# A change to a kernel

A Trainium2 kernel in raw Bass. Each change is traced through the code before it is run; then its result is given, and at the end why.

## The inputs

From the reference program:

~~~python
D_MODEL = 2048
BATCH = 1
SEQ = 256
DEPTH = 2
CTX_LEN = 256
GRID_W = 64
D_MIX = D_MODEL
D_CONV = D_MIX // 2
D_RET = D_MIX - D_CONV
RET_HEADS = 8
RET_HEAD_DIM = D_RET // RET_HEADS
CONV_WIDTH = 3
CHUNK = 128
D_IN = 4 * D_CONV + 4 * D_RET
ROPE_BASE = 10000.0
RET_DECAY_OFFSET = 5.0
EPS = 1e-6
DEPTH_2 = 1
HEAD_DIM = 128
MIX_WIDTH = D_MODEL
N_HEADS_TOTAL = MIX_WIDTH // HEAD_DIM
N_HEADS_SB = N_HEADS_TOTAL // 2
N_HEADS_DIL = N_HEADS_TOTAL - N_HEADS_SB
SB_WIDTH = N_HEADS_SB * HEAD_DIM
DIL_WIDTH = N_HEADS_DIL * HEAD_DIM
IN_WIDTH = 3 * (SB_WIDTH + DIL_WIDTH)
IN_SPLITS = (SB_WIDTH, 2 * SB_WIDTH, 3 * SB_WIDTH, 3 * SB_WIDTH + DIL_WIDTH, 3 * SB_WIDTH + 2 * DIL_WIDTH)
D_FF = -(-8 * D_MODEL // (3 * 256)) * 256
PLI_DIM = 256
BLOCK = 128
DIL_GROUPS = ((128, 1), (512, 4), (2048, 16))
NUM_BUCKETS = 32
MAX_DISTANCE = 2048
RMS_EPS = 1e-6
_first_inputs = second_inputs
_narrow_inputs = second_inputs
_drawn_inputs = setup_inputs
def setup_inputs(seed=0):
    out = dict(first_inputs(seed))
    for name, value in second_inputs(seed + 1).items():
        if name != "x":
            out[name + "_2"] = value
    return out
def setup_inputs(seed=0):
    import zlib
    import numpy as np
    out = dict(_drawn_inputs(seed))
    spreads = {}
    factors = {}
    for name, (base, spread) in spreads.items():
        noise = np.random.default_rng([zlib.crc32(name.encode()), seed]).standard_normal(out[name].shape)
        drawn = base * np.exp(spread * noise) if base else spread * noise
        out[name] = jnp.asarray(drawn.astype(out[name].dtype))
    for name, factor in factors.items():
        out[name] = (out[name] * factor).astype(out[name].dtype)
    return out
~~~

## The kernel

This version passes the check below. Parts that the changes do not touch are left out, as marked.

~~~python
import numpy as np
import concourse.bass as bass
import concourse.mybir as mybir
from contextlib import ExitStack, contextmanager
P = 128
D = 2048
KT = D // P
TOK = 256
HALF = 1024
HEADS = 8
FF = 5632
FKT = FF // P
EPS = 1e-6
SLOTS = 4
LEAD = 3
SIDE_SLOTS = 2
# ... lines 17 to 24 left out
BASE, SHAPE = {}, {}
# ... lines 26 to 75 left out
    earlier = (key < q).astype(np.float32).reshape(P, 512)
    earlier = np.concatenate([earlier[:, 0:256], earlier[:, 384:512]], 1)
# ... lines 78 to 131 left out
def build(nc, a, out):
# ... lines 133 to 139 left out
    with top:
        X = sb(top, "X", [P, 4 * D])
# ... lines 142 to 157 left out
        first = ExitStack()
# ... lines 159 to 220 left out
        h_hi = sb(block2, "h_hi", [P, KT * 256], F32R)
        h_lo = sb(block2, "h_lo", [P, KT * 256], F32R)
# ... lines 223 to 225 left out
        f_hi = sb(ffn, "f_hi", [P, FKT * 256], F32R)
        f_lo = sb(ffn, "f_lo", [P, FKT * 256], F32R)
# ... lines 228 to 241 left out
        main = [top.enter_context(nc.psum_tensor(f"main{i}", [P, 512], F32)) for i in range(4)]
        aux = [top.enter_context(nc.psum_tensor(f"aux{i}", [P, 512], F32)) for i in range(4)]
        S = {}
# ... lines 245 to 250 left out
        hi_split, lo_split = sem("hi_split"), sem("lo_split")
        eaten = sem("eaten")
        a_in = [sem(f"a_in{i}") for i in range(2)]
        x_cols = [sem(f"x_cols{i}") for i in range(4)]
        free_a, free_d = sem("free_a"), sem("free_d")
        for n in ("side_col half_a half_d side_used side_sum side_T loads_c loads_p act_chain dve_chain pool_chain "
                  "consts lgx lgd cx cz csplit a_hi_split a_lo_split a_eaten sq_done sq_used x_scaled md_c md_T md_d mg_s mg_d mg_w mg_in mg1_in norm_sum norm_root norm_rstd xs_a xs_d tmp_a tmp_d "
                  "wide_in xT_ready h_hi_ready h_ready cv_y cv_q cv_done cf_s cf_q cf_r y_scaled "
# ... lines 259 to 265 stand in the diff
        amat = lambda n: maskd[:, 768 + ATTN_MATS.index(n) * P:768 + (ATTN_MATS.index(n) + 1) * P]
        wd = lambda n: wide[:, WIDE.index(n) * 512:(WIDE.index(n) + 1) * 512]
        wd3 = lambda n: wd(n).rearrange("p (b q) -> p b q", b=2)
        col = lambda n, j=0: cols[:, ds(COLS[n] + j, 1)]
        colv = lambda n, w: cols[:, COLS[n]:COLS[n] + w]
        x3 = X[:, :].rearrange("p (t d) -> p t d", t=4)
        rr = X[:, 2 * D:4 * D].rearrange("p (t d) -> p t d", t=2)
        y_of = [X[:, :].rearrange("p (k n) -> p k n", n=512),
                X[:, 2 * D:4 * D].rearrange("p (k n) -> p k n", n=256)]
        tokens = [4, 2]
        by_act = {"in0_conv", "in0_ret", "in1_conv", "in1_ret", "sb", "dil", "out2", "ffn_down", "gate"}
        done_a, done_d, na, nd = {}, {}, 1, 1
        for name, c, per, w in PHASES:
            done_a[name], done_d[name] = na, nd
# ... lines 280 to 290 left out
        def chunk_end(name, c):
            if name == "in0_conv":
                return BASE[name] + c * SHAPE[name][1]
            return BASE[name] + (c + 1) * SHAPE[name][1]
        xs4 = [qk[:].rearrange("p t n -> p (t n)"), qT[:], kT[:], dtmp[:]]
        def conv_bank(L, par, i):
            return (main[i], 0) if L == 0 else (main[2 * par + i % 2], 256 * (i // 2))
        def conv_psum(L, par, i):
            bank, c0 = conv_bank(L, par, i)
            return bank[:, c0:c0 + tokens[L] * P]
# ... lines 301 to 307 left out
        def prep_index(n):
            return {1: 2, 3: 3, 5: 4, 7: 5}[n]
        def norm_groups(k):
            return {0: (0, 1), 2: (2,), 4: (3,)}.get(k, ())
        def norm_bank(T, kg, kk):
            if T == 4:
                return aux[kk], 0
            return aux[2 * (kg % 2) + kk // 2], 256 * (kk % 2)
        out_head = [{0: ["r0"], 1: ["r1", "c"], 2: ["r2", "r3"], 3: ["r4", "r5", "g"], 4: ["r6"], 5: ["r7"], 6: ["s"], 7: []},
                    {0: ["r0"], 1: ["r1"], 2: ["r2", "r3"], 3: ["r4"], 4: ["r5", "r6"], 5: ["r7"], 6: ["s"], 7: []}]
        def run_out_head(L, k, ret, split, side, gate):
            for what in out_head[L][k]:
                if what[0] == "r":
                    ret(int(what[1]))
                elif what == "s":
                    split(7)
                elif what == "c":
# ... lines 325 to 336 left out
        def last_head(front, back, split, k):
# ... lines 338 to 359 left out
        def _(sp):
# ... lines 361 to 403 left out
            for c in range(4):
                for t in range(2):
                    sp.wait_ge(s["gt_x"], 2 * c + t + 1)
                    sp.dma_start(out[t * P:(t + 1) * P, c * 512:(c + 1) * 512], x3[:, t, c * 512:(c + 1) * 512]).then_inc(s["stored"], 16)
            sp.wait_ge(s["stored"], 128)
        @block.gpsimd
        def _(pool):
# ... lines 411 to 471 left out
            pool.wait_ge(s["fin_x"], 8)
            pool.dma_start(mixrow[:], a["rows"][1, :].partition_broadcast(P)).then_inc(s["mix_in"], 16)
            pool.wait_ge(s["eaten"], chunk_end("ffn_up", 21))
            pool.dma_start(frow[:], a["rows"][2, :].partition_broadcast(P)).then_inc(s["fr_in"], 16)
            pool.wait_ge(s["eaten"], chunk_end("ffn_down", 2) + 13)
            pool.dma_start(ptok[:], a["pT"]).then_inc(s["pt_in"], 16)
        @block.scalar
        def _(act):
# ... lines 480 to 483 left out
            def split(p, slot, w=1024):
                if isinstance(p, int) and p >= PIECES:
                    return
                act.wait_ge(raw_in[slot], 16 * ((p - slot) // SLOTS) + 16 if isinstance(p, int) else 4 * (p - slot) + 16)
                if not (isinstance(p, int) and p < SLOTS):
                    act.wait_ge(eaten, p - SLOTS + 1)
                A(w_hi[:, slot, 0:w], raw[:, slot, 0:w], ACT.Copy).then_inc(hi_split, 1)
# ... lines 491 to 515 left out
            def side_columns(chunk):
# ... lines 517 to 519 left out
                for v in range(vectors):
                    bank = aux[side_bank[chunk]] if vectors == 1 else aux[2 + v]
                    for j in range(4):
                        ins = A(side_junk, bank[:, j * P:(j + 1) * P], ACT.Copy, accum_out=side_cols[:, v, j:j + 1])
# ... lines 524 to 543 left out
            def norm_xs(m, kg):
                if kg > 0:
                    act.wait_ge(s["xT_ready"], m - 8)
# ... lines 547 to 549 left out
            def norm_step(n, L, A_cols, B_cols, kg):
                m = 8 + kg
                if kg == 0:
                    act.wait_ge(s["norm_rstd"], n + 1)
                    norm_xs(m, 0)
                    act.wait_ge(s["consts"], 5)
                act.wait_ge(s["xT_ready"], m - 7)
                act.wait_ge(s["h_ready"], m)
                for kk in range(2):
                    for b in range(2):
                        ins = A(u[:, kk, b * 256:(b + 1) * 256], aux[kk][:, b * 256:(b + 1) * 256], ACT.Identity,
                                scale=A_cols(b, 4 * kg + kk), bias=B_cols(b, 4 * kg + kk))
                ins.then_inc(s["tmp_a"], 1)
                if kg < 3:
                    norm_xs(m + 1, kg + 1)
                act.wait_ge(s["tmp_a"], m + 1)
                act.wait_ge(s["tmp_d"], m + 1)
                A(act_hi[:, kg * 2048:(kg + 1) * 2048], u[:].rearrange("p t n -> p (t n)"), ACT.Copy).then_inc(s["h_hi_ready"], 1)
            a_layer = lambda b, kt: mod_a[:, b, kt:kt + 1]
            b_layer = lambda b, kt: (modT[:, b, kt:kt + 1] if L == 0 else sideT[:, b, 16 + kt:17 + kt])
            xf = [qT, kT]
            def mix_group(kg, k):
                if k == 2:
                    act.wait_ge(s["x_grp"], kg + 1)
# ... lines 574 to 577 left out
                    ins.then_inc(s["fin_sq"], 1)
                if k == 4:
                    act.wait_ge(s["xT_ready"], 5 + kg)
                    for kk in range(4):
                        kt = 4 * kg + kk
                        bank, c0 = norm_bank(2, kg, kk)
                        ins = A(mix_hi[:, kt * 256:(kt + 1) * 256], bank[:, c0:c0 + 256], ACT.Copy, scale=mix_a[:, kt:kt + 1])
                    ins.then_inc(s["h_hi_ready"], 1)
            def prepare(n, A_cols, k, groups=None):
# ... lines 587 to 596 stand in the diff
                    act.wait_ge(s["x_grp"], 4 * j + kg + 1)
                    for t in range(2):
                        ch.link(A(xs2[:, t, :], x3[:, t, kg * 512:(kg + 1) * 512], ACT.Square, accum_out=ssq[:, t, kg:kg + 1]))
                if k == 5:
                    act.sem_inc(s["pre_sq"], 1)
                if k == 6:
                    norm_root(n, 2)
            def conv(L, e, par, k):
                W = tokens[L] * P
                if k == 0:
                    act.wait_ge(eaten, chunk_end(f"in{L}_conv", e))
                    act.wait_ge(s["cv_done"], 8 * L + e + 1)
                    A(qT[:, 0:W], conv_psum(L, par, 0), ACT.Copy).then_inc(s["half_a"], 1)
                    A(scores[:, 1024:1536][:, 0:W], conv_psum(L, par, 2), ACT.Silu).then_inc(free_a, 1)
# ... lines 611 to 613 left out
            def ret(L, e, k):
                T = tokens[L]
                if k == 0:
                    act.wait_ge(s["rt_y"], 8 * L + e + 1)
                    for t in range(0, 4, 2):
                        act.wait_ge(s["bank_done"], banks[f"in{L}_ret"] + 3 * e + t + 1)
                        lo, n = (128, 256) if t >= T else (0, 512)
                        ins = A(u[:, t, lo:lo + n], main[t][:, lo:lo + n], ACT.Copy)
                        if t == 0:
                            ins.then_inc(s["half_a"], 1)
                    ins.then_inc(free_a, 1)
                if k == 1:
                    act.wait_ge(free_d, done_d[f"in{L}_ret"] + e + 1)
                    act.wait_ge(free_a, done_a[f"in{L}_ret"] + e + 1)
# ... lines 628 to 647 left out
            def branch(j, L):
                W = tokens[L] * P
                if j < 7:
                    act.wait_ge(eaten, BASE[f"in{L}_ret"] + 57 + (j if L == 0 else j // 2))
# ... lines 652 to 658 left out
            def out_layer(L, e, k):
# ... lines 660 to 665 left out
                if k == 2:
                    act.sem_inc(s["out_sq"], 1)
            def early_heads(j):
                act.wait_ge(s["a_y"], 2 * j + 3)
                A(o_hi[:, ds(512 * j, 512)], X[:, ds(2 * D + 512 * j, 512)], ACT.Copy).then_inc(s["p_hi_ready"], 1)
            def front(name, e, par, k):
                n = e + (8 if name == "dil" else 0)
                if k == 0:
                    act.wait_ge(s["norm_rstd"], 4)
                    act.wait_ge(s["bank0_done"], n + 1)
                    A(u2s[:, par, 0, :], main[2 * par][:, 0:384], ACT.Copy, scale=scale_h[:, 0:1]).then_inc(free_a, 1)
# ... lines 677 to 686 left out
                elif k == 4:
                    act.wait_ge(s["d_L"], e + 1)
                    ch.link(A(t2[:, 0:256], t1[:, 0:256], ACT.Exp, bias=rmax[:, 0:1], accum_out=rsums[:, par, 0:1]))
                    ch.link(A(t2[:, 256:384], t1[:, 256:384], ACT.Exp, bias=rmax[:, 1:2], accum_out=rsums[:, par, 1:2]))
                    act.sem_inc(s["d_p"], 1)
            def back(name, e, par, k):
# ... lines 693 to 696 left out
                if k == 4:
                    act.wait_ge(s["a_o"], n + 1)
                    if name == "dil":
                        act.wait_ge(s["d_r"], e + 1)
                    for t in range(2):
                        sc = rsums[:, par, t:t + 1] if name == "dil" else 1.0
                        ch.link(A(hjunk[:], aux[3][:, t * P:(t + 1) * P], ACT.Square, scale=sc, accum_out=hsq[:, t:t + 1]))
                    A(hroot[:], hsq[:], ACT.Sqrt, bias=col("eps"), scale=1.0 / P).then_inc(s["a_sq"], 1)
            def plain_out(name, e, par, k):
                if k == 0:
                    act.wait_ge(free_a, done_a[name] + e)
                    act.wait_ge(eaten, chunk_end(name, e))
                    for t in range(2):
                        pause()
                        to = (maskd[:, 0:512] if t == 0 else qkT[:]) if name == "out2" else xs2[:, t, :]
                        ins = A(to, main[2 * par + t][:, :], ACT.Square, accum_out=ssq[:, t, ds(e, 1)])
                    ins.then_inc(free_a, 1)
            def ffn_up(e, par, k):
                if k == 0:
                    act.wait_ge(s["f_g"], e + 1)
                    A(fs, fs, ACT.Silu).then_inc(s["f_s"], 1)
                if k == 2:
                    act.wait_ge(s["f_p"], e + 1)
                    pause()
                    A(f_hi[:, ds(e * 512, 512)], ff, ACT.Copy).then_inc(s["f_hi"], 1)
            def gate(e, par, k):
                if k == 0:
                    act.wait_ge(s["norm_rstd"], 8)
                    act.wait_ge(eaten, chunk_end("gate", e))
                    if e > 0:
                        act.wait_ge(s["gt_x"], 2 * e)
                    for t in range(2):
                        ins = A(sig[:, t, :], main[2 * par + t][:, :], ACT.Sigmoid, scale=scale_h[:, t:t + 1])
                    ins.then_inc(free_a, 1)
            def first_affine(kg, half):
                n = 2 * kg + half
                kt = 2 * n
                act.wait_ge(s["consts"], kg + 1)
                act.wait_ge(s["x_scaled"], kt + 1)
                if n > 1:
                    act.wait_ge(s["h_ready"], n - 1)
                for b in range(2):
                    ins = A(u[:, 2 * half, b * 256:(b + 1) * 256], X[:, kt * 512 + b * 256:kt * 512 + (b + 1) * 256], ACT.Identity,
                            scale=mod_a[:, b, kt:kt + 1], bias=modT[:, b, kt:kt + 1])
                ins.then_inc(s["tmp_a"], 1)
            def first_high(kg, half):
# ... lines 743 to 745 left out
                A(act_hi[:, n * 1024:(n + 1) * 1024], u[:, 2 * half:2 * half + 2, :].rearrange("p t n -> p (t n)"), ACT.Copy).then_inc(s["h_hi_ready"], 1)
            def mod_copy(i):
                act.wait_ge(eaten, 8 * i + 8)
# ... lines 749 to 753 left out
            act.sem_inc(free_a, 1)
# ... lines 755 to 761 left out
            for p in range(LEAD):
                split(p, p)
            for q in range(LAST - LEAD):
# ... lines 765 to 779 left out
                split(q + LEAD, (q + LEAD) % SLOTS)
# ... lines 781 to 845 left out
            def proj_out(k):
                act.wait_ge(eaten, BASE["proj"] + k + 1)
# ... lines 848 to 854 left out
            first = BASE["proj"] + LEAD
# ... lines 856 to 868 left out
        def _(dve):
            ch = Chain(dve, s["dve_chain"])
            V = nc.vector
            def split(p, slot, w=1024):
                if isinstance(p, int) and p >= PIECES:
                    return
                dve.wait_ge(hi_split, p + 1)
                V.tensor_tensor(out=w_lo[:, slot, 0:w], in0=raw[:, slot, 0:w], in1=w_hi[:, slot, 0:w].bitcast(F32), op=ALU.subtract).then_inc(lo_split, 1)
            def phase(name, head, epi, last=False):
                chunks, per, _ = SHAPE[name]
                base = BASE[name]
                def body(c, cs, step):
                    for k in range(per):
                        step(k)
                        last = name == "in0_ret" and isinstance(c, int) and c == 7
# ... lines 884 to 914 left out
            def side_piece(chunk, k):
# ... lines 916 to 921 left out
                for j in range(2):
                    for v in range(vectors):
                        to = side_acc[:, chunk % 2 if vectors == 1 else v, :]
                        w, cs = side_raw[:, k % SIDE_SLOTS, j * 512:(j + 1) * 512], cvec[:, 4 * k + 2 * j + v:4 * k + 2 * j + v + 1]
                        if k == 0 and j == 0:
                            ins = V.tensor_scalar(out=to, in0=w, scalar1=cs, scalar2=None, op0=ALU.mult)
                        else:
                            ins = V.scalar_tensor_tensor(out=to, in0=w, scalar=cs, in1=to, op0=ALU.mult, op1=ALU.add)
# ... lines 930 to 946 left out
            def layer_step(L, A_cols, B_cols, kg):
# ... lines 948 to 950 left out
                dve.wait_ge(s["xT_ready"], m - 7)
                for kk in range(2, 4):
                    for b in range(2):
                        ins = V.tensor_scalar(out=u[:, kk, b * 256:(b + 1) * 256], in0=aux[kk][:, b * 256:(b + 1) * 256],
                                              scalar1=A_cols(b, 4 * kg + kk), scalar2=B_cols(b, 4 * kg + kk), op0=ALU.mult, op1=ALU.add)
# ... lines 956 to 959 left out
                dve.wait_ge(s["h_hi_ready"], m + 1)
                cs = slice(kg * 2048, (kg + 1) * 2048)
                V.tensor_tensor(out=act_lo[:, cs], in0=u[:].rearrange("p t n -> p (t n)"), in1=act_hi[:, cs].bitcast(F32), op=ALU.subtract).then_inc(s["h_ready"], 1)
                dve.wait_ge(s["h_ready"], m + 1)
            def norm_step(n, T, tmp, hi, lo, A_cols, B_cols, kg):
                m = 4 * prep_index(n) + kg
                dve.wait_ge(s["xT_ready"], m - 7)
                dve.wait_ge(s["h_hi_ready"], m + 1)
                for kk in range(4):
                    kt = 4 * kg + kk
                    bank, c0 = norm_bank(T, kg, kk)
                    for b in range(T // 2):
                        src = bank[:, c0 + b * 256:c0 + b * 256 + 256]
                        sl = slice(kt * T * P + b * 256, kt * T * P + b * 256 + 256)
                        if B_cols:
                            ch.link(V.tensor_scalar(out=tmp[:, b * 256:b * 256 + 256], in0=src, scalar1=A_cols(b, kt), scalar2=B_cols(b, kt), op0=ALU.mult, op1=ALU.add))
                            ins = V.tensor_tensor(out=lo[:, sl], in0=tmp[:, b * 256:b * 256 + 256], in1=hi[:, sl].bitcast(F32), op=ALU.subtract)
                        else:
                            ins = V.scalar_tensor_tensor(out=lo[:, sl], in0=src, scalar=A_cols(b, kt), in1=hi[:, sl].bitcast(F32), op0=ALU.mult, op1=ALU.subtract)
                        if kk < 3 or b < T // 2 - 1:
                            ch.link(ins)
                ins.then_inc(s["h_ready"], 1)
                dve.wait_ge(s["h_ready"], m + 1)
            a_layer = lambda b, kt: mod_a[:, b, kt:kt + 1]
            b_layer = lambda b, kt: (modT[:, b, kt:kt + 1] if L == 0 else sideT[:, b, 16 + kt:17 + kt])
            xf = [qT, kT]
            def mix_group(kg, k):
                if k == 1:
                    if kg == 0:
                        dve.wait_ge(s["gate_row"], 16)
                    else:
                        dve.wait_ge(s["fin_sq"], kg)
                    cs = slice(kg * 512, (kg + 1) * 512)
                    for t in range(2):
                        ins = V.tensor_tensor(out=xf[t][:], in0=x3[:, t, cs], in1=gates[:, 1, cs], op=ALU.mult)
                    ins.then_inc(s["x_grp"], 1)
                if k == 5:
                    norm_step(3, 2, None, mix_hi, mix_lo, lambda b, kt: mix_a[:, kt:kt + 1], None, kg)
            def early_heads(j):
                dve.wait_ge(s["p_hi_ready"], 17 + j)
                V.tensor_tensor(out=o_lo[:, ds(512 * j, 512)], in0=X[:, ds(2 * D + 512 * j, 512)], in1=o_hi[:, ds(512 * j, 512)].bitcast(F32),
# ... lines 1001 to 1009 stand in the diff
                    split(first, first % SLOTS)
                    x_group(1)
                    low(0)
                    split(first + 1, (first + 1) % SLOTS)
                    x_group(2)
                    low(1)
                    split(first + 2, (first + 2) % SLOTS)
                    x_group(3)
                    split(first + 3, (first + 3) % SLOTS)
                elif k == 0:
# ... lines 1020 to 1029 left out
                if k == 6:
                    dve.wait_ge(s["pre_sq"], prep_index(n) - 3)
                    norm_sum(n, 2, scale_h)
            def conv(L, e, par, k):
# ... lines 1034 to 1037 left out
                if k == 0:
                    dve.wait_ge(eaten, chunk_end(f"in{L}_conv", e))
# ... lines 1040 to 1049 left out
                if k == 4:
# ... lines 1051 to 1053 left out
                    dve.wait_ge(free_a, done_a[f"in{L}_conv"] + e + 1)
# ... lines 1055 to 1060 left out
            def ret(L, e, k):
# ... lines 1062 to 1064 left out
                if k == 0:
                    for t in (1, 3):
                        if t == 1:
                            dve.wait_ge(s["bank_done"], banks[f"in{L}_ret"] + 3 * e + 2)
                        else:
                            dve.wait_ge(eaten, chunk_end(f"in{L}_ret", e))
                        lo, w = (128, 256) if t >= T else (0, 512)
                        ins = V.tensor_copy(out=u[:, t, lo:lo + w], in_=main[t][:, lo:lo + w])
# ... lines 1073 to 1076 left out
                    dve.wait_ge(free_a, done_a[f"in{L}_ret"] + e + 1)
                    ch.link(V.tensor_tensor(out=qk[:], in0=u[:, 0:2, 0:256], in1=wd3("cos"), op=ALU.mult))
                    halves = lambda ap: ap.rearrange("p t (a h f) -> p t a h f", a=4, h=2)
                    src, dst, sn = halves(u[:, 0:2, 0:256]), halves(rot), halves(wd3("sin"))
# ... lines 1081 to 1122 left out
            def split_step(n, hi, lo, src, W, k):
                dve.wait_ge(s["p_hi_ready"], 8 * n + k + 1)
                V.tensor_tensor(out=lo[:, 2 * k * W:2 * (k + 1) * W], in0=src(k), in1=hi[:, 2 * k * W:2 * (k + 1) * W].bitcast(F32), op=ALU.subtract).then_inc(s["p_lo_ready"], 1)
# ... lines 1126 to 1130 left out
            def out_layer(L, e, par, k):
                T = tokens[L]
                if k == 0:
                    if L == 1:
                        dve.wait_ge(eaten, chunk_end(f"out{L}", e))
                    dve.wait_ge(s["mg_in"] if L == 0 else s["mg1_in"], 32 if L == 0 else 16)
                    for t in range(T):
                        gt = gates[:, t // 2, ds(512 * e, 512)]
                        if L == 0:
                            dve.wait_ge(s["bank_done"] if t < 3 else eaten, banks["out0"] + 3 * e + t + 1 if t < 3 else chunk_end("out0", e))
                        ins = V.tensor_tensor(out=u[:, t, :], in0=main[(2 * par if L else 0) + t][:, :], in1=gt, op=ALU.mult)
# ... lines 1142 to 1150 left out
            def front(name, e, par, k):
                n = e + (8 if name == "dil" else 0)
                if k == 0:
                    dve.wait_ge(eaten, chunk_end(name, e))
                    V.tensor_scalar(out=u2s[:, par, 1, :], in0=main[2 * par + 1][:, 0:384], scalar1=scale_h[:, 1:2], scalar2=None, op0=ALU.mult).then_inc(free_d, 1)
                if name == "sb":
                    neg = maskd[:, 0:384]
                    if k == 4:
# ... lines 1159 to 1164 left out
                        ch.link(V.scalar_tensor_tensor(out=t3[:], in0=aux[1][:, 0:384], scalar=P ** -0.5, in1=t2[:], op0=ALU.mult, op1=ALU.subtract))
                else:
                    if k == 3:
# ... lines 1168 to 1173 left out
                        V.tensor_reduce(out=rmax[:, 1:2], in_=t1[:, 256:384], axis=AX.X, op=ALU.max, negate=True).then_inc(s["d_L"], 1)
                    if k == 6:
                        dve.wait_ge(s["d_pT"], e + 1)
                        V.tensor_copy(out=aT[:, 0:384], in_=aux[2][:, 0:384]).then_inc(s["a_aT"], 1)
                        dve.wait_ge(s["d_p"], e + 1)
                        V.reciprocal(out=rsums[:, par, :], in_=rsums[:, par, :]).then_inc(s["d_r"], 1)
                        dve.wait_ge(s["d_r"], e + 1)
            def back(name, e, par, k):
# ... lines 1182 to 1188 left out
                if k == 5:
                    dve.wait_ge(s["a_sq"], n + 1)
                    ch.link(V.reciprocal(out=hr[:], in_=hroot[:]))
                    if name == "dil":
                        ch.link(V.tensor_tensor(out=hr[:], in0=hr[:], in1=rsums[:, par, :], op=ALU.mult))
                    for t in range(2):
                        ins = V.tensor_scalar(out=on[:, t, :], in0=aux[3][:, t * P:(t + 1) * P], scalar1=hr[:, t:t + 1], scalar2=None, op0=ALU.mult)
                    ins.then_inc(s["a_n"], 1)
                if k == 7:
                    dve.wait_ge(s["a_yT"], n + 1)
                    V.tensor_scalar(out=y_of[1][:, ds(n, 1), :].rearrange("p a n -> p (a n)"), in0=aux[0][:, 0:256], scalar1=col("head", n), scalar2=None,
                                    op0=ALU.mult).then_inc(s["a_y"], 1)
# ... lines 1201 to 1214 stand in the diff
                blocks = lambda ap: ap.rearrange("p (b n) -> p b n", b=2)
                inv = inv_row[:].unsqueeze(1).to_broadcast([P, 2, 256])
                if k == 0:
                    dve.wait_ge(eaten, chunk_end("ffn_up", e))
                    V.tensor_tensor(out=blocks(fs), in0=blocks(main[2 * par][:, :]), in1=inv, op=ALU.mult).then_inc(s["f_g"], 1)
                    V.tensor_tensor(out=blocks(ff), in0=blocks(main[2 * par + 1][:, :]), in1=inv, op=ALU.mult).then_inc(free_d, 1)
                if k == 1:
                    dve.wait_ge(free_d, done_d["ffn_up"] + e + 1)
                    dve.wait_ge(s["f_s"], e + 1)
                    V.tensor_tensor(out=ff, in0=ff, in1=fs, op=ALU.mult).then_inc(s["f_p"], 1)
                if k == 2:
                    dve.wait_ge(s["f_hi"], e + 1)
                    sl = ds(e * 512, 512)
                    V.tensor_tensor(out=f_lo[:, sl], in0=ff, in1=f_hi[:, sl].bitcast(F32), op=ALU.subtract).then_inc(s["f_lo"], 1)
                    dve.wait_ge(s["f_lo"], e + 2)
            def up_start(k):
                prepare(5, ln("ffnpre"), residual, k)
                if k == 6:
                    for t in range(2):
                        ins = V.tensor_scalar(out=diag[t], in0=mat("ident"), scalar1=scale_h[:, t:t + 1], scalar2=None, op0=ALU.mult)
                    ins.then_inc(s["inv_d"], 1)
                if k == 7:
                    dve.wait_ge(s["inv_T"], 1)
                    V.tensor_copy(out=inv_row[:], in_=aux[0][:, 0:256]).then_inc(s["inv_in"], 1)
                    dve.wait_ge(s["inv_in"], 1)
            def gate(e, par, k):
                if k == 0:
                    dve.wait_ge(free_a, done_a["gate"] + e + 1)
# ... lines 1243 to 1245 left out
                    for t in range(2):
                        xt = x3[:, t, ds(512 * e, 512)]
                        V.tensor_tensor(out=xt, in0=xt, in1=sig[:, t, :], op=ALU.add).then_inc(s["gt_x"], 1)
                    dve.wait_ge(s["gt_x"], 2 * e + 2)
                    dve.sem_inc(free_d, 1)
            for n in ("side_T", "cv_done", "rt_y", "rt_sT", "a_y", "f_lo"):
# ... lines 1252 to 1258 left out
            V.tensor_tensor(out=parts[:, :, 2:4], in0=pairs, in1=parts[:, :, 0:2].bitcast(F32), op=ALU.subtract).then_inc(s["csplit"], 1)
            for p in range(LEAD):
                split(p, p)
            def turned(i):
                kg, first = i // 2, 16 if i % 2 == 0 else 0
# ... lines 1264 to 1267 left out
                to = modT[:, :, first + 4 * kg:first + 4 * kg + 4]
                bias_cols = cols[:, COLS["bmod0"] + first + 4 * kg:COLS["bmod0"] + first + 4 * kg + 4].unsqueeze(1).to_broadcast([P, 2, 4])
# ... lines 1270 to 1276 left out
            def first_affine(kg, half):
                n = 2 * kg + half
                kt = 2 * n + 1
                dve.wait_ge(s["consts"], kg + 1)
                dve.wait_ge(s["x_scaled"], kt + 1)
                for b in range(2):
                    ins = V.tensor_scalar(out=u[:, 2 * half + 1, b * 256:(b + 1) * 256], in0=X[:, kt * 512 + b * 256:kt * 512 + (b + 1) * 256],
                                          scalar1=mod_a[:, b, kt:kt + 1], scalar2=modT[:, b, kt:kt + 1], op0=ALU.mult, op1=ALU.add)
                ins.then_inc(s["tmp_d"], 1)
            def a_split(j):
                dve.wait_ge(s["a_hi_split"], j + 1)
                V.tensor_tensor(out=a_lo[:, j % 2, :], in0=a_raw[:, j % 2, :], in1=a_hi[:, j % 2, :].bitcast(F32), op=ALU.subtract).then_inc(s["a_lo_split"], 1)
            def first_low(kg, half):
                n = 2 * kg + half
                dve.wait_ge(s["tmp_d"], n + 1)
                dve.wait_ge(s["h_hi_ready"], n + 1)
                cs = slice(n * 1024, (n + 1) * 1024)
                V.tensor_tensor(out=act_lo[:, cs], in0=u[:, 2 * half:2 * half + 2, :].rearrange("p t n -> p (t n)"), in1=act_hi[:, cs].bitcast(F32),
                                op=ALU.subtract).then_inc(s["h_ready"], 1)
# ... lines 1296 to 1326 left out
            def start_layer1():
# ... lines 1328 to 1331 left out
                dve.wait_ge(s["out_sq"], 4)
# ... lines 1333 to 1361 left out
            ln = lambda name: (lambda b, kt: col(name, kt))
            def sb_start(k):
# ... lines 1364 to 1366 left out
                if k == 5:
                    dve.wait_ge(s["out_sq"], 8)
                    norm_sum(2, 2, rstd)
                    dve.wait_ge(s["fin_sq"], 4)
# ... lines 1371 to 1378 left out
            def final_x(t, first):
                xt = x3[:, t, ds(first, 512)]
                V.scalar_tensor_tensor(out=xt, in0=xt, scalar=rstd[:, t:t + 1], in1=gates[:, 1, ds(first, 512)], op0=ALU.mult, op1=ALU.mult).then_inc(s["fin_x"], 1)
            def sb_step(e, par, k):
                head_steps(front, back, "sb", e, par, k)
                if k == 6:
# ... lines 1385 to 1387 left out
                    elif par == 1:
# ... lines 1389 to 1393 left out
                    dve.wait_ge(s["bT5"], 16 * P // 8)
                head_steps(front, back, "dil", e, par, k)
                if k in (2, 5) and par == 0 and not isinstance(e, int):
                    early_heads(e - 2 if k == 2 else e - 1)
            phase("sb", sb_start, sb_step)
            phase("dil", lambda k: head_steps(front, back, "sb", 7, 1, k), dil_step)
            dve.wait_ge(s["fin_x"], 8)
            dve.wait_ge(s["mix_in"], 16)
# ... lines 1402 to 1407 stand in the diff
            def down_step(e, par, k):
                if e == 0 and k == 0:
                    dve.wait_ge(s["fr_in"], 16)
                plain_out("ffn_down", frow, e, par, k)
                if isinstance(e, int) and e == 2 and k == 18:
                    dve.wait_ge(s["px_h"], 1)
# ... lines 1414 to 1419 stand in the diff
            gate(3, 1, 0)
        @block.tensor
        def _(pe):
            ch = Chain(pe, s["act_chain"])
            mm = nc.tensor.matmul
            tr = lambda o, i: nc.tensor.transpose(o, i, mat("ident"))
            def piece(name, c, cs, k, parts, tw):
                chunks, per, w = SHAPE[name]
                slot = (BASE[name] + (c if isinstance(c, int) else cs) * per + k) % SLOTS
# ... lines 1429 to 1431 left out
                if k == 0 and not by_bank:
# ... lines 1433 to 1435 left out
                    if by_last:
                        pe.wait_ge(free_a, done_a[name] - (1 if by_last in by_act else 0))
                    else:
                        pe.wait_ge(free_a, (done_a[name] + c - back) if name in by_act else done_a[name])
# ... lines 1440 to 1442 left out
                for t, (bank, c0, c1, stat) in enumerate(parts):
                    if name in ("sb", "dil") and k == per - 1 and t == 1:
                        ins.then_inc(s["bank0_done"], 1)
                    if name in banks and k == per - 1 and t > 0:
                        ins.then_inc(s["bank_done"], 1)
                    if k == 0 and by_bank:
# ... lines 1449 to 1451 left out
                        elif t % 2 == 0:
                            pe.wait_ge(s["half_a"] if t == 0 else free_a, a0 + before if t == 0 else done_a[name] + before)
                        else:
                            pe.wait_ge(s["half_d"] if t == 1 else free_d, d0 + before if t == 1 else done_d[name] + before)
                    if isinstance(stat, int):
                        hi, lo, step = (h_hi, h_lo, 256) if name == "ffn_up" else (act_hi, act_lo, 512)
                        for j in range(2):
                            kt, w0 = 2 * k + j, j * n + c0
                            for i, (x, w_part) in enumerate(((hi, w_hi), (hi, w_lo), (lo, w_hi))):
                                ins = mm(bank[:, stat:stat + c1], w_part[:, slot, w0:w0 + P], x[:, kt * step:kt * step + c1],
# ... lines 1462 to 1464 left out
                    for j in range(2):
                        hi, lo = stat(2 * k + j)
                        for i, (x, w_part) in enumerate(((hi, w_hi), (hi, w_lo), (lo, w_hi))):
                            ins = mm(bank[:, c0:c1], x, w_part[:, slot, j * n + c0:j * n + c1],
                                     start=(k == 0 and j == 0 and i == 0), stop=(k == per - 1 and j == 1 and i == 2))
                ins.then_inc(eaten, 1)
            def phase(name, head, epi, parts, tw=512, last=False, ready=None):
                chunks, per, w = SHAPE[name]
                def body(c, cs, step):
                    for k in range(per):
                        if k == 0 and name == "in0_conv" and cs > 0:
# ... lines 1476 to 1485 left out
                        if k == 1 and (name == "in0_ret" or name == "in0_conv" and cs > 0):
# ... lines 1487 to 1490 left out
                        piece(name, c, cs, k, parts(cs if paired[name] else 0), tw)
                body(0, 0, head)
                if epi and last:
                    for c in range(1, chunks):
                        body(c, c % 2, lambda k: epi(c - 1, (c - 1) % 2, k))
                elif epi:
# ... lines 1497 to 1505 left out
            def rows(hi, lo, T, blocks):
                def make(t):
                    return lambda kt: tuple(x[:, kt * T * P + t * P:kt * T * P + (t + 1) * P] for x in (hi, lo))
                return [(bank, c0, c1, make(t)) for t, bank, c0, c1 in blocks]
            def gate_turn():
                pe.wait_ge(s["rt_sT"], 9)
                pe.wait_ge(s["side_T"], SIDE_CHUNKS + 1)
                for r, (v, first) in enumerate(((0, 0), (1, 0), (0, 48))):
                    ins = tr(aux[0][0:KT, r * P:(r + 1) * P], sideT[:, v, first:first + KT])
                ins.then_inc(s["mg_s"], 1)
            def side_total(chunk):
                pe.wait_ge(s["side_used"], 8 * chunk + 11)
                for v in range(1 if isinstance(chunk, int) and chunk in only_x else 2):
                    late = isinstance(chunk, int) and chunk in only_x
                    bank, part = (aux[side_bank[chunk]], chunk % 2) if late else (aux[2 + v], v)
                    for j in range(4):
                        ins = tr(bank[:, j * P:(j + 1) * P], side_acc[:, part, j * P:(j + 1) * P])
                ins.then_inc(s["side_sum"], 1)
            def stay_warm(bank, n):
                for _ in range(n):
# ... lines 1526 to 1541 stand in the diff
                ins.then_inc(s["xT_ready"], 1)
            def norm_head(n, T, xs, before, warm):
                def step(k):
                    for kg in norm_groups(k):
                        if kg == 0:
                            if T == 2:
                                pe.wait_ge(free_a, done_a[before] - (1 if before in ("ffn_up", "gate") else 0))
                                pe.wait_ge(free_d, done_d[before] - 1)
                            stay_warm(main[0] if T == 2 else aux[3], warm[0])
                        norm_T(n, T, xs, kg)
                    if k == 0:
# ... lines 1553 to 1559 stand in the diff
                T = tokens[L]
                n = 8 * L + e
                tok = (2, 3, 0, 1)
                if k == 1:
                    pe.wait_ge(free_a, done_a[f"in{L}_ret"] + e + 1)
                    pe.wait_ge(s["rt_rope"], n + 1)
                    for t in range(T):
                        tr(aux[0][:, t * P:(t + 1) * P], qk[:, t, 0:P] if t < 2 else u[:, t, 0:P])
# ... lines 1568 to 1593 left out
            def front(name, e, par, k):
                n = e + (8 if name == "dil" else 0)
                if k == 1:
                    pe.wait_ge(free_a, done_a[name] + e + 1)
                    pe.wait_ge(free_d, done_d[name] + e + 1)
                    if not (isinstance(n, int) and n == 0):
                        pe.wait_ge(s["a_y"], n)
# ... lines 1601 to 1604 left out
                q, kk = qkT[:, 0:256], qkT[:, 256:512]
                if k == 2:
                    pe.wait_ge(s["a_qk"], n + 1)
                    if name == "sb":
                        mm(aux[1][:, 0:256], kk[:, 0:P], q, start=True, stop=True)
                        ins = mm(aux[1][:, 256:384], kk[:, P:2 * P], q[:, P:2 * P], start=True, stop=True)
                    else:
                        mm(aux[1][:, 0:256], q[:, P:2 * P], kk, start=True, stop=True)
                        ins = mm(aux[1][:, 256:384], q[:, 0:P], kk[:, 0:P], start=True, stop=True)
# ... lines 1614 to 1618 left out
                if k == 6 and name == "dil":
                    pe.wait_ge(s["d_p"], e + 1)
                    for b in range(3):
                        ins = tr(aux[2][:, b * P:(b + 1) * P], t2[:, b * P:(b + 1) * P])
                    ins.then_inc(s["d_pT"], 1)
            def back(name, e, par, k):
                n = e + (8 if name == "dil" else 0)
                if k == 3:
                    pe.wait_ge(s["a_aT"], n + 1)
                    of = {"sb": {0: [(0, 0)], 1: [(0, P), (1, 2 * P)]}, "dil": {0: [(0, 2 * P)], 1: [(0, 0), (1, P)]}}[name]
                    for t in range(2):
                        for i, (b, c0) in enumerate(of[t]):
                            ins = mm(aux[3][:, t * P:(t + 1) * P], aT[:, c0:c0 + P], u2s[:, par, b, 256:384], start=(i == 0), stop=(i == len(of[t]) - 1))
                    ins.then_inc(s["a_o"], 1)
                if k == 7:
                    pe.wait_ge(s["a_n"], n + 1)
                    for t in range(2):
                        ins = tr(aux[0][:, t * P:(t + 1) * P], on[:, t, :])
                    ins.then_inc(s["a_yT"], 1)
# ... lines 1638 to 1650 left out
            def a_bank(j, t):
                sec = (2, 1, 3, 0)[t]
                if t == 0:
                    pe.wait_ge(s["h_ready"], j + 1)
                    pe.wait_ge(s["a_lo_split"], j + 1)
                for i in range(2):
                    kt, w0 = 2 * j + i, i * 512 + sec * P
# ... lines 1658 to 1663 left out
            for q in range(LAST):
# ... lines 1665 to 1672 left out
                for j in range(2):
                    kt = 2 * k + j
# ... lines 1675 to 1677 left out
                ins.then_inc(eaten, 1)
# ... lines 1679 to 1724 left out
            def sb_start(k):
                if k == 3:
                    norm_T(3, 2, None, 3)
                if k % 2 == 0:
                    pe.wait_ge(s["h_ready"], 13 + k // 2)
# ... lines 1730 to 1734 left out
            phase("out2", lambda k: last_head(front, back, nothing, k), lambda e, par, k: None, two(o_hi, o_lo), ready=lambda k: pe.wait_ge(s["p_lo_ready"], 16 + k + 1))
            up_norm = norm_head(5, 2, None, "ffn_up", (18, 6))
            def up_start(k):
                up_norm(k)
                if k == 7:
                    pe.wait_ge(s["inv_d"], 1)
                    for t in range(2):
                        ins = mm(aux[0][:, t * P:(t + 1) * P], mat("ones"), diag[t], start=True, stop=True)
                    ins.then_inc(s["inv_T"], 1)
            up_blocks = lambda par: [(main[2 * par + b // 2], b * P, 256, 256 * (b % 2)) for b in range(4)]
            phase("ffn_up", up_start, lambda e, par, k: None, up_blocks)
            def down_ready(k):
                if k == 21:
                    pe.wait_ge(s["f_lo"], 23)
                elif k == 0:
                    pe.wait_ge(s["f_lo"], 22)
            phase("ffn_down", nothing, lambda e, par, k: None, two(f_hi, f_lo), ready=down_ready)
            def proj(k):
                if k < 2:
                    pe.wait_ge(free_a, done_a["ffn_down"] + 3 + k)
                    pe.wait_ge(free_d, done_d["ffn_down"] + 3 + k)
# ... lines 1756 to 1759 left out
                for t in range(2):
                    for j in range(2):
                        cs = slice(j * 256 + t * P, j * 256 + (t + 1) * P)
# ... lines 1763 to 1765 left out
                ins.then_inc(eaten, 1)
# ... lines 1767 to 1773 left out
            def gate_start(k):
                if k in (2, 4):
                    norm_T(7, 2, None, k // 2 + 1)
                if k % 2 == 0:
                    pe.wait_ge(s["h_ready"], 4 * prep_index(7) + k // 2 + 1)
# ... lines 1779 to 1842 left out
~~~

## The check

Each version is built for the chip and then run in the instruction-level simulator with its race detector on. The run must end, and the outputs must be finite and agree with the reference within bounds. A version can fail by a data race, a semaphore race, a deadlock, NaN or inf, wrong values, a read of memory that it has not written, or a refusal by the build. The simulator fills memory that was never written with NaN and refuses most reads of bytes that still belong to an earlier tile. The race detector takes semaphore waits and drains, with what follows from them, as order. Queue order serves between TensorE's matmuls and transposes, except in the row-tile case below; on another engine it does not order a compute instruction's write after an earlier compute instruction's read, whatever the distance. It also counts as data races, when nothing orders them, two engines on one PSUM bank and 32-partition quadrant, reads included; two matmuls from different row tiles of one tiling mode into one bank and quadrant; and two Pool instructions in which different Q7 cores both read or both write the same 16 partitions, the cores being counted from each operand's start partition. A wait on an engine's compute instruction covers its earlier compute instructions. Most reads of SBUF or PSUM bytes last written under another tensor's name are refused, padding included.

## Change 1, to the kernel above

~~~diff
--- before.py
+++ after.py
@@ -259,7 +259,7 @@
                   "p_hi_ready p_lo_ready rt_dz rt_e rt_ec stats_done msb_read act_pause rt_D rt_rope rt_z rt_T "
                   "rt_qa rt_kd rt_s rt_sT rt_o rt_v rt_sq rt_n rt_yT rt_y out_x x_in gate_row x_grp pre_sq mask_in "
                   "bT bT2 bT3 bT4 bT5 mix_in fr_in pt_in p_ready px_h pj_done bank_done a_T a_qk a_z s_l s_lk s_lat s_s s_e a_aT a_o "
-                  "a_sq a_n a_yT a_y d_L d_p d_pT d_r f_g f_s f_p inv_d inv_T inv_in f_hi f_lo bank0_done fin_sq fin_x gt_x stored out_sq").split():
+                  "a_sq a_n a_yT a_y d_L d_p d_pT d_r f_g f_s f_p inv_d inv_T inv_in f_hi f_lo bank0_done x_half xT_half hh_half h_half fin_sq fin_x gt_x stored out_sq").split():
             sem(n)
         s = S
         mat = lambda n: mats[:, MATS.index(n) * P:(MATS.index(n) + 1) * P]
@@ -587,10 +587,16 @@
                 j = prep_index(n) - 3
                 for kg in norm_groups(k) if groups is None else groups:
                     m = 4 * prep_index(n) + kg
-                    act.wait_ge(s["xT_ready"], m - 7)
+                    if kg == 0:
+                        act.wait_ge(s["xT_half"], 1 if n == 5 else 2)
+                    else:
+                        act.wait_ge(s["xT_ready"], m - 7)
                     for kk in range(4):
                         kt = 4 * kg + kk
                         bank, c0 = norm_bank(2, kg, kk)
+                        if kg == 0 and kk == 2:
+                            ins.then_inc(s["hh_half"], 1)
+                            act.wait_ge(s["xT_ready"], m - 7)
                         ins = A(h_hi[:, kt * 256:(kt + 1) * 256], bank[:, c0:c0 + 256], ACT.Copy, scale=A_cols(0, kt))
                     ins.then_inc(s["h_hi_ready"], 1)
                 for kg in {1: (0, 1), 3: (2,), 5: (3,)}.get(k, ()):
@@ -1001,9 +1007,25 @@
                                 op=ALU.subtract).then_inc(s["p_lo_ready"], 1)
             def prepare(n, A_cols, new_x, k):
                 def x_group(kg):
-                    new_x(kg).then_inc(s["x_grp"], 1)
+                    if kg == 0:
+                        new_x(0, 256).then_inc(s["x_half"], 1)
+                        new_x(256, 512).then_inc(s["x_grp"], 1)
+                    else:
+                        new_x(kg * 512, (kg + 1) * 512).then_inc(s["x_grp"], 1)
+                def low_of(kts):
+                    for kt in kts:
+                        bank, c0 = norm_bank(2, kt // 4, kt % 4)
+                        sl = slice(kt * 256, (kt + 1) * 256)
+                        ins = V.scalar_tensor_tensor(out=h_lo[:, sl], in0=bank[:, c0:c0 + 256], scalar=A_cols(0, kt), in1=h_hi[:, sl].bitcast(F32), op0=ALU.mult, op1=ALU.subtract)
+                    return ins
                 def low(kg):
-                    norm_step(n, 2, None, h_hi, h_lo, A_cols, None, kg)
+                    m = 4 * prep_index(n) + kg
+                    if kg == 0:
+                        dve.wait_ge(s["hh_half"], 1 if n == 5 else 2)
+                        low_of((0, 1)).then_inc(s["h_half"], 1)
+                    dve.wait_ge(s["h_hi_ready"], m + 1)
+                    low_of((2, 3) if kg == 0 else range(4 * kg, 4 * kg + 4)).then_inc(s["h_ready"], 1)
+                    dve.wait_ge(s["h_ready"], m + 1)
                 if k == 0 and n == 7:
                     first = BASE["proj"] + LEAD
                     x_group(0)
@@ -1201,14 +1223,14 @@
                     dve.wait_ge(s["a_y"], n + 2)
             def plain_out(name, row, e, par, k):
                 if k == 0:
-                    dve.wait_ge(free_a, done_a[name] + e + 1)
+                    dve.wait_ge(eaten, chunk_end(name, e))
                     cs = ds(e * 512, 512)
                     for t in range(2):
                         ins = V.tensor_tensor(out=rr[:, t, cs], in0=main[2 * par + t][:, :], in1=row[:, cs], op=ALU.mult)
                     ins.then_inc(free_d, 1)
-            def residual(kg):
+            def residual(first, last):
                 for t in range(2):
-                    cs = slice(kg * 512, (kg + 1) * 512)
+                    cs = slice(first, last)
                     ins = V.scalar_tensor_tensor(out=x3[:, t, cs], in0=rr[:, t, cs], scalar=rstd[:, t:t + 1], in1=x3[:, t, cs], op0=ALU.mult, op1=ALU.add)
                 return ins
             def ffn_up(e, par, k):
@@ -1402,6 +1424,7 @@
             phase("out2", lambda k: last_head(front, back, early_heads, k),
                   lambda e, par, k: plain_out("out2", mixrow, e, par, k))
             plain_out("out2", mixrow, 3, 1, 0)
+            dve.wait_ge(free_a, done_a["out2"] + 4)
             norm_sum(4, 2, rstd)
             dve.wait_ge(free_d, done_d["ffn_up"])
             phase("ffn_up", up_start, ffn_up)
@@ -1414,6 +1437,7 @@
                     V.tensor_tensor(out=p_lo[:], in0=ptok[:], in1=p_hi[:].bitcast(F32), op=ALU.subtract).then_inc(s["p_ready"], 1)
             phase("ffn_down", lambda k: ffn_up(21, 1, k), down_step)
             down_step(3, 1, 0)
+            dve.wait_ge(free_a, done_a["ffn_down"] + 4)
             norm_sum(6, 2, rstd)
             dve.wait_ge(free_d, done_d["gate"])
             phase("gate", lambda k: prepare(7, ln("pli"), residual, k), gate, last=True)
@@ -1526,16 +1550,23 @@
                     mm(bank[:, 0:P], mat("ident"), mat("ones"), start=True, stop=True)
             def norm_T(n, T, xs, kg):
                 m = 4 * prep_index(n) + kg
+                halves = n > 3 and kg == 0
                 if T == 4:
                     pe.wait_ge(s["xs_a"], m - 7)
                     pe.wait_ge(s["xs_d"], m - 7)
                     pe.wait_ge(s["tmp_a"], m)
                     pe.wait_ge(s["tmp_d"], m)
                 else:
-                    pe.wait_ge(s["x_grp"], m - 11)
+                    if halves:
+                        pe.wait_ge(s["x_half"], 1 if n == 5 else 2)
+                    else:
+                        pe.wait_ge(s["x_grp"], m - 11)
                     pe.wait_ge(s["h_ready"], m - 1 if kg > 0 else m)
                 for kk in range(4):
                     bank, c0 = norm_bank(T, kg, kk)
+                    if halves and kk == 2:
+                        ins.then_inc(s["xT_half"], 1)
+                        pe.wait_ge(s["x_grp"], m - 11)
                     for t in range(T):
                         src = xs[t][:, kk * P:(kk + 1) * P] if T == 4 else x3[:, t, (4 * kg + kk) * P:(4 * kg + kk + 1) * P]
                         ins = tr(bank[:, c0 + t * P:c0 + (t + 1) * P], src)
@@ -1553,7 +1584,11 @@
                         if T == 4:
                             pe.wait_ge(free_d, done_d[before])
                         stay_warm(main[0], warm[1])
-                    if k % 2 == 0:
+                    if k == 0 and n == 5:
+                        pe.wait_ge(s["h_half"], 1)
+                    elif k == 1 and n == 5:
+                        pe.wait_ge(s["h_ready"], 4 * prep_index(n) + 1)
+                    elif k % 2 == 0:
                         pe.wait_ge(s["h_ready"], 4 * prep_index(n) + k // 2 + 1)
                 return step
             def ret(L, e, k):
~~~

### Trace

1. The hunks in order.
 - Names: adds semaphores `x_half`, `xT_half`, `hh_half`, `h_half`.
 - ACT `prepare`: group 0 waits `xT_half`; after two of four copies it raises `hh_half`, then waits `xT_ready`. It reads `aux`, writes `h_hi`.
 - DVE `prepare`: group 0 of the new x comes in two 256-column halves (`x_half`, then `x_grp`). `low` is written out, with `h_half` after kt 0 and 1.
 - DVE `plain_out`: the wait on `free_a` at `done_a[name] + e + 1` becomes a wait on `eaten` at `chunk_end(name, e)`. It reads `main[2 * par + t]`, writes `rr`.
 - `residual` takes column bounds.
 - DVE top level: a `free_a` wait at `+ 4` before `norm_sum(4, ...)` and before `norm_sum(6, ...)`.
 - PE `norm_T`: for n > 3 and kg == 0, waits `x_half`, raises `xT_half` after kk 1, then waits `x_grp`.
 - PE `norm_head`: for n == 5, k 0 waits `h_half`, k 1 waits `h_ready` at 17.

2. Counts of the new semaphores. `x_half` is raised once in `x_group(0)`, which runs for n = 5 and n = 7, so it reaches 1 and then 2. PE waits 1 for n = 5 and 2 for n = 7. `xT_half` is raised under `halves = n > 3 and kg == 0`, so `norm_T(3, ...)` in the "sb" phase does not raise it; it also goes 1, 2. `hh_half` and `h_half` are raised in the group-0 branches only. Each has one raising engine, so the thresholds identify their event. This closes by `1 if n == 5 else 2`.

3. Is the first half of x complete when `x_half` fires? `residual(0, 256)` issues t = 0 and t = 1 and returns the t = 1 instruction. PE's transposes for kk 0 and 1 read columns 0 to 255 of both tokens. A wait on a DVE instruction covers the earlier DVE ones, so t = 0 is covered. The second half is columns 256 to 511, read by kk 2 and 3, which come after `pe.wait_ge(s["x_grp"], m - 11)`. For n = 5, m = 16 and that is 5, which matches four counts from the mix groups plus one. Closed.

4. Banks of the split group. `norm_bank(2, 0, kk)` gives `aux[0]` for kk 0, 1 and `aux[1]` for kk 2, 3. While PE writes `aux[1]`, ACT reads `aux[0]`, which is a different bank. DVE reads `aux[0]` only after `hh_half`, raised by the kk = 1 copy; after that ACT is on `aux[1]`, since `act.wait_ge(s["xT_ready"], m - 7)` and the kk 2 copy follow. DVE reaches `aux[1]` after `h_hi_ready`, raised by ACT's last copy. So the three engines follow one another per bank. Group 1 goes to `aux[2]` and `aux[3]`. Group 2 returns to `aux[0]` with m = 18 and waits `h_ready` at 17, which is the end of group 0's low part. Closed.

5. Matmuls on the half-ready operand for n = 5. At k = 0 the piece reads kt = 0 and 1 of `h_hi` and `h_lo`; `h_half` comes after DVE's low for kt 0, 1, and DVE had waited `hh_half`, so both parts are ordered. At k = 1 it reads kt 2 and 3 and waits `4 * 4 + 1` = 17. At k = 2 the threshold is 18, k = 4 gives 19, k = 6 gives 20. The counts agree with `low`, which raises `h_ready` once per group. For n = 7 `gate_start` waits `4 * 5 + 1` = 21 at k = 0, the full group. Closed.

6. Deadlock around the halves? DVE's x halves precede `low(0)`; PE needs `x_half`, then `x_grp`, both raised by DVE before it blocks on `hh_half`. ACT needs `xT_half`, raised by PE without any wait on ACT in between. The DVE order for n = 5 is partly in left-out lines; for n = 7 `x_group(0)` stands first. The printed lines show no cycle.

7. The `plain_out` change. ACT's `plain_out` waits `act.wait_ge(free_a, done_a[name] + e)` and `act.wait_ge(eaten, chunk_end(name, e))`, then runs `A(to, main[2 * par + t][:, :], ACT.Square, accum_out=...)` for t = 0, 1, and then raises `free_a`. DVE now waits `dve.wait_ge(eaten, chunk_end(name, e))` and runs `V.tensor_tensor(out=rr[:, t, cs], in0=main[2 * par + t][:, :], ...)` for t = 0, 1.
 Trip e = 0, par = 0: both are released by the same `eaten` value, and both start on `main[0]`, all 128 partitions. Then both take `main[1]`. A middle trip e = 1, par = 1: both take `main[2]`, then `main[3]`. Last trip e = 3, par = 1: again `main[2]` and `main[3]` on both.
 The old threshold `done_a[name] + e + 1` was met exactly by ACT's raise after its reads of chunk e, so it was the only printed line that put DVE's reads after ACT's.

8. Does another chain order the two? One candidate is DVE's `split`, which waits `hi_split` at p + 1, raised by ACT's split of piece p. For the last out2 chunk the call `plain_out("out2", mixrow, 3, 1, 0)` stands at top level right after the phase, and the new `dve.wait_ge(free_a, done_a["out2"] + 4)` stands after the call, too late for it. Splits that DVE made earlier run LEAD = 3 ahead, so the latest piece is about `chunk_end` + 2; ACT's split of that piece needs `eaten` at `chunk_end` - 1, whereas ACT's reads need `chunk_end`. Such a split is naturally issued before the reads, so waiting on it does not cover them. The phase bodies (lines 884 to 914 and 491 to 515) are left out, so their exact interleaving is not visible, but order between these reads would have to come through an ACT instruction after the Squares.
 In the reverse direction, ACT's only printed waits are on `free_a`, which is its own count, and `eaten`; neither is raised by DVE after the `rr` product. `ins.then_inc(free_d, 1)` is not waited on by ACT's `plain_out`.

9. Are two reads harmless? The Trainium skill's PSUM page states that any two different engines on one bank and 32-partition quadrant at once collide, ScalarE read with VectorE read included, and that colliding reads mostly return wrong data. The check likewise counts reads. Full-partition operands share all four quadrants. The same pattern repeats in "ffn_down" with `main[2 * par + t]`, for four further chunks.

10. Remaining places. The moved `free_a` waits at `done_a["out2"] + 4` and `done_a["ffn_down"] + 4` cover `ssq` before `norm_sum`, as e = 3 gave + 4 before. New operands are slices of existing buffers, and `low_of` has one PSUM input beside an SBUF one, which is legal. Nothing new is unwritten: `h_hi` for kt 0, 1 is written before `hh_half`.

11. Weighing: the half-group handshake holds up in counts, banks and data. The one fault is the dropped ACT-to-DVE order in `plain_out`: Square and product read the same two banks with only `eaten` behind both, and this is first met at chunk 0 of out2. The forecast is a PSUM bank conflict reported as a data race.

Verdict before the run: it fails with a data race (chance of passing: 3 in 100).

### Result

The version failed with a data race.

~~~text
PsumBankConflict: PSUM bank conflict (core 0): Activation READ(main0) and the earlier DVE READ(main0) both use PSUM bank 0, partitions 0-31, and nothing orders them: the earlier instruction is DVE instruction #1848 and engine Activation is only synchronized with DVE instructions through #1845.
Prior Instruction I-7524 : DVE TensorTensor wait:S[eaten]>=512 out=[dt.float32@X_set+4096:[[8192, 128], [1, 512]]] in=[dt.float32@main0_set:[[512, 128], [1, 512]], dt.float32@mixrow_set:[[2048, 128], [1, 512]]] op=AluOpType.mult 
Current Instruction I-3650 : ACT Activation out=[dt.float32@maskd_set:[[896, 128], [1, 512]], dt.float32@ssq_set:[[16, 128], [1, 1]]] in=[dt.float32@main0_set:[[512, 128], [1, 512]], 0, 1, 0] func=ActivationFunctionType.Square 
~~~

## Trying a fix

Step 7 found this fault. DVE #1848, the `rr` product waiting `eaten>=512`, and ACT's `Square` both read `main0`, while Activation is synchronized with DVE only through #1845. The `free_a` threshold `done_a[name] + e + 1` must return, for "out2" and "ffn_down" alike.

~~~diff
--- before.py
+++ after.py
@@ -1224,5 +1224,5 @@
             def plain_out(name, row, e, par, k):
                 if k == 0:
-                    dve.wait_ge(eaten, chunk_end(name, e))
+                    dve.wait_ge(free_a, done_a[name] + e + 1)
                     cs = ds(e * 512, 512)
                     for t in range(2):
~~~

ACT raises `free_a` to `done_a[name] + e + 1` after both Squares of chunk e, and it waited for `eaten` before them, so DVE's products follow the matmuls and ACT's reads in both phases. The two top-level waits stay and ask for a count already reached. No count changes. The remaining risk is a fault in the half-group handshake that the first message hid; its printed counts and banks hold, but DVE's order for n = 5 lies partly in left-out lines. Chance of passing: 90 in 100.

The patched version passed the check.

The run confirms that restoring the `free_a` wait in `plain_out` passes the simulator check with the half-group handshake kept; the patched version was not run on a chip. The patch cures the fault. It gives up the change's earlier start of DVE's products, and with it any overlap of the two engines on different banks within one chunk. The two added top-level waits are now redundant. "ffn_down" was not tested alone.

## Why change 1 failed

The deciding rule is the check's: two engines on one PSUM bank and 32-partition quadrant need an order, reads included. A shared `eaten` value orders each engine after the matmuls, but neither engine after the other. Before the change, DVE's `free_a` wait, met by ACT's raise after its two Squares, protected these reads.

The Trainium skill's PSUM page measures ScalarE-read with VectorE-read as a collision with mostly wrong data, so on a chip these reads could return wrong data whenever they overlap (not run).

The trace in hindsight. The forecast was right. Step 7 decided it, by setting both engines' waits on the same `eaten` value beside the same `main` reads; step 9 supplied the rule that reads collide.

The message confirms step 11's place, chunk 0 of out2 on `main[0]`. Step 8 rested on left-out phase bodies when it dismissed other chains; the message settles that for the reported ACT read. The passing run of the patched version keeps the printed half-group handshake, which supports steps 2 to 6 in the simulator. It also answers step 6's doubt about the partly unseen DVE order, since that run did not deadlock. The ffn_down collision named in step 9 was not run separately.

To carry over. When a wait on another engine's release is replaced by a wait on the producer, list every access by another engine to the same PSUM bank and quadrant: even two reads, by ScalarE and VectorE, need an order, which may be kept bank by bank.
